# A change to a kernel

A Trainium2 kernel in raw Bass. Each change is traced through the code before it is run; then its result is given, and at the end why.

## The inputs

From the reference program:

~~~python
D_MODEL = 1024
BATCH = 1
SEQ = 1024
DEPTH = 2
GLA_HEADS = 4
GLA_DK = 64
GLA_DV = 128
GLA_GATE_RANK = 16
GLA_TAU = 16.0
GLA_CHUNK = 64
MLA_HEADS = 4
MLA_NOPE = 128
MLA_ROPE = 64
MLA_V = 128
MLA_Q_RANK = 256
MLA_KV_RANK = 128
ROPE_THETA = 10000.0
ATTN_BLOCK = 128
D_GLA = GLA_HEADS * GLA_DV
D_MLA = MLA_HEADS * MLA_V
D_MIX = D_GLA + D_MLA
D_FF = 4 * D_MODEL
N_MOD = 6
RMS_EPS = 1e-6
IN_SIZES = (GLA_HEADS * GLA_DK, GLA_HEADS * GLA_DK, D_GLA, D_GLA, GLA_GATE_RANK,
            MLA_Q_RANK, MLA_KV_RANK, MLA_ROPE)
D_IN = sum(IN_SIZES)
DEPTH_2 = 1
HEAD_DIM = 64
D_ATTN = D_MODEL // 2
N_HEADS = D_ATTN // HEAD_DIM
DILATED_GROUPS = ((128, 1), (512, 4), (2048, 16))
N_GROUPS = len(DILATED_GROUPS)
N_QKV = 3 * N_GROUPS * N_HEADS * HEAD_DIM
D_HYENA = D_MODEL // 2
HYENA_ORDER = 2
FILTER_EMB = 33
FILTER_WIDTH = 64
DECAY_TARGET = 1e-2
FAST_DECAY_PCT = 0.3
SLOW_DECAY_PCT = 1.5
N_IN = N_QKV + D_ATTN + 3 * D_HYENA + D_HYENA + 2 * D_MODEL
LN_EPS = 1e-5
def setup_inputs(seed=0):
    out = dict(first_inputs(seed))
    for name, value in second_inputs(seed + 1).items():
        if name != "x":
            out[name + "_2"] = value
    return out
def setup_inputs(seed=0):
    import zlib
    import numpy as np
    out = dict(_drawn_inputs(seed))
    spreads = {}
    factors = {'gla_out_norm': 7.305,
     'q_a_norm': 8.0,
     'kv_a_norm': 8.0,
     'q_norm_nope': 8.0,
     'k_norm_nope': 8.0,
     'q_norm_rope': 8.0,
     'k_norm_rope': 8.0,
     'b_ada_2': 54.908,
     'b_in_2': 64.0,
     'conv_b_2': 64.0,
     'filt_freq_2': 13.216,
     'filt_bias_2': 25.211,
     'w_proj_attn_2': 10.452,
     'b_out_2': 64.0,
     'ln_b_2': 5.907,
     'filt_b2_2': 2.941,
     'filt_b3_2': 4.241}
    for name, (base, spread) in spreads.items():
        noise = np.random.default_rng([zlib.crc32(name.encode()), seed]).standard_normal(out[name].shape)
        drawn = base * np.exp(spread * noise) if base else spread * noise
        out[name] = __import__('jax').numpy.asarray(drawn.astype(out[name].dtype))
    for name, factor in factors.items():
        out[name] = (out[name] * factor).astype(out[name].dtype)
    return out
~~~

## The kernel

This version passes the check below. Parts that the changes do not touch are left out, as marked.

~~~python
import math
from contextlib import ExitStack
from dataclasses import dataclass
import numpy as np
import concourse.bass as bass
from concourse import mybir
from concourse.alu_op_type import AluOpType as ALU
F = mybir.dt.float32
R = mybir.dt.float32r
I32 = mybir.dt.int32
U8 = mybir.dt.uint8
ACT = mybir.ActivationFunctionType
AX = mybir.AxisListType
P = 128
S = 1024
HS = 512
# ... lines 17 to 28 left out
HALF = (slice(0, HS), slice(HS, S))
# ... lines 30 to 33 left out
def vec_layout():
    at = 0
    def put(name, n):
        nonlocal at
        VCOLS[name] = at
        at += n
# ... lines 40 to 50 left out
    put("b_in_2", 72)
    put("conv_w", 36)
# ... lines 53 to 59 stand in the diff
    put("invf", 1)
    return at
# ... lines 62 to 65 left out
        self.sem, self.n, self.at = sem, 0, {}
        Signal.every.append(self)
    def next(self, *event, by=1):
        self.n += by
        self.at[event] = self.n
        return self.sem, by
# ... lines 72 to 74 left out
    def now(self):
        return self.sem, self.n
# ... lines 77 to 92 left out
TILE = 11.3
# ... lines 94 to 118 left out
def step_at(u, s):
    return project_at(4 * (u + 1)) + BUSY_TILE / 2 * s - 0.1
# ... lines 121 to 138 stand in the diff
def weight_plan():
    plan = [(("dft", cs, m), filter_tick(cs, m, 0)) for cs in range(2) for m in range(4)]
# ... lines 141 to 146 left out
    plan += [(("win2", tile), project_at(p)) for p, tile in enumerate(PROJECTED)]
# ... lines 148 to 160 left out
WEIGHTS = weight_plan()
TILE_OF = {}
# ... lines 163 to 165 left out
class Memory:
    def __init__(self, nc, top):
        def sb(ctx, name, shape, dt=F):
            return ctx.enter_context(nc.sbuf_tensor(name, shape, dt))
        self.PS = top.enter_context(nc.psum_tensor("PS", [P, 8, HS], F))
# ... lines 171 to 173 left out
        self.WL = sb(top, "WL", [P, 2, S], R)
        self.adab = sb(top, "adab", [P, 2, S])
# ... lines 176 to 182 left out
        self.cond = sb(top, "cond", [P, S])
# ... lines 184 to 187 left out
        with ExitStack() as c:
# ... lines 189 to 201 left out
            self.ft = sb(c, "ft", [P, 4, HS])
            self.fev = sb(c, "fev", [P, 2, HS])
# ... lines 204 to 209 stand in the diff
                self.VT = sb(c, "VT", [P, 8, HS])
            self.wol = [sb(mix, "wol0", [P, 4, S], R), sb(mix, "wol1", [P, 4, S], R)]
# ... lines 212 to 253 left out
        with ExitStack() as c:
# ... lines 255 to 261 left out
            with ExitStack() as c2:
# ... lines 263 to 268 left out
                self.nst = sb(c2, "nst", [P, 2])
                self.gh = sb(c2, "gh", [P, 2, HS])
# ... lines 271 to 282 stand in the diff
            self.tmp4 = sb(c, "tmp4", [P, 2, HS])
# ... lines 284 to 289 left out
def build(nc, D, out):
    Signal.every.clear()
    top = ExitStack()
    with top:
        m = Memory(nc, top)
        def signal(name):
            return Signal(top.enter_context(nc.semaphore(name)))
        PS, X, raw, WH, WL, QK, VT = m.PS, m.X, m.raw, m.WH, m.WL, m.QK, m.VT
        ident, ones, vecs, mod, mod1 = m.ident, m.ones, m.vecs, m.mod, m.mod1
        bank = [PS[:, b, :] for b in range(8)]
        MODS = [mod[:, 0:48], mod[:, 48:96], mod[:, 96:120]]
        t_eps = m.col[:, 0:1]
        def vc(name, i=0, rows=slice(0, P)):
            c = VCOLS[name] + i
            return vecs[rows, c:c + 1]
        def halves(ap):
            return ap.rearrange("p (a b) -> p a b", a=2)
        def by_block(ap, n=8):
            return ap.rearrange("p (n s) -> p n s", n=n)
        PE_OWN, ACT_OWN, DVE_OWN, POOL_OWN = signal("pe_own"), signal("act_own"), signal("dve_own"), signal("pool_own")
        CONST = signal("const_loaded")
        COL = signal("eps_column_set")
        W_RAW = [signal("weights_loaded_0"), signal("weights_loaded_1")]
        W_HI, W_LO, W_MM = signal("weights_high"), signal("weights_low"), signal("weights_multiplied")
# ... lines 314 to 321 left out
        DEC_IN, FI_PE, FI_DVE, FI_ACT, FI_POOL = (signal("decay_loaded"), signal("filter_pe"), signal("filter_dve"),
# ... lines 323 to 336 left out
        LS_PE, LS_ACT, LS_DVE, LS_POOL = signal("ln_pe"), signal("ln_act"), signal("ln_dve"), signal("ln_pool")
# ... lines 338 to 344 stand in the diff
        XB_IN = signal("x_back")
        FO_ACT, FO_DVE = signal("wout2_act"), signal("wout2_dve")
        FN_ACT, FN_DVE, FN_POOL, OUT = signal("final_act"), signal("final_dve"), signal("final_pool"), signal("out_stored")
        def source(key):
            if key[0] == "wout":
                _, l, part, two = key
                return D["wout"][l, 2 * two:2 * two + 2, :, HS * part:HS * part + HS].rearrange("m p k -> p m k")
# ... lines 352 to 359 stand in the diff
            for j, (key, _) in enumerate(WEIGHTS):
# ... lines 361 to 369 stand in the diff
                act.wait_ge(*W_RAW[j % 2][j])
# ... lines 371 to 378 stand in the diff
                                  ALU.subtract).then_inc(*W_LO.next(j))
        def weight_tile(j, k=8):
            return (WH[:, j % 2, :].rearrange("p (k m) -> p k m", k=k),
                    WL[:, j % 2, :].rearrange("p (k m) -> p k m", k=k))
        def ada_pool(pool):
            for k, (w, j, at) in enumerate(ADA):
# ... lines 385 to 395 left out
                src = D["w_ada"][w, j] if w < 2 else D["w_ada_2"][j]
# ... lines 397 to 399 left out
        def ada_dve(dve):
            for k, (w, j, at) in enumerate(ADA):
# ... lines 402 to 419 left out
                to = 8 if one == 32 else 0
# ... lines 421 to 423 left out
        def setup_sp(sp):
# ... lines 425 to 428 left out
            sp.dma_start(m.feat[:, :], D["feat"]).then_inc(*FE_IN.next(0, by=16))
            sp.dma_start(m.fw1[:, :], D["fw1"]).then_inc(*FE_IN.next(0, by=16))
            sp.dma_start(m.fw23[:, 0, :], D["fw2"]).then_inc(*FE_IN.next(0, by=16))
# ... lines 432 to 437 stand in the diff
                sp.dma_start(m.dec[:, nt, :], D["decay"][nt]).then_inc(*DEC_IN.next(0, by=16))
# ... lines 439 to 502 left out
        def filters_pe(pe):
            for cs, nt, at in FILTER_TICKS:
                yield FILTERS + 12 + at
                par, n4 = nt // 4, nt % 4
# ... lines 507 to 519 left out
        def filters_dve(dve):
            for cs, nt, at in FILTER_TICKS:
# ... lines 522 to 524 left out
                for o in range(2):
                    s = (2 * nt + o) % 4
                    dve.wait_ge(*FI_PE[cs, nt, o])
                    if 16 * cs + 2 * nt + o > 3:
                        was = (cs, nt - 2, o) if nt > 1 else (0, nt + 6, o)
# ... lines 530 to 533 left out
                if nt + cs == 0:
                    for o in range(2):
# ... lines 536 to 542 stand in the diff
                                  ALU.subtract).then_inc(*FI_DVE.next("low", (cs, nt, 0)))
# ... lines 544 to 561 left out
        def filter_spectra_pe(pe):
            for cs in range(2):
                for mt in range(4):
                    j = TILE_OF["dft", cs, mt][0]
                    wh, wl = weight_tile(j)
                    for nt in range(8):
                        yield filter_tick(cs, mt, nt)
                        par = nt // 4
                        if mt == 0:
# ... lines 571 to 577 stand in the diff
                        for w, r in ((wh, m.hh), (wh, m.hl), (wl, m.hh)):
# ... lines 579 to 760 left out
        def gemm_pe(pe, j, at, hi, lo, b, first, free, step=1.4):
            wh, wl = weight_tile(j)
            for k in range(8):
                yield at + step * k
                if k == 0:
                    pe.wait_ge(*W_LO[j])
                if first:
                    first(k)
                for hf in range(2):
                    if k == 0:
                        free(hf)
                    for w, r in ((wh, hi), (wh, lo), (wl, hi)):
                        mm = pe.matmul(bank[b + hf], w[:, k, :], r[:, k, HALF[hf]],
                                       start=k == 0 and w is wh and r is hi, stop=k == 7 and w is wl)
                    if k == 7:
                        mm.then_inc(*W_MM.next(*((j,) if hf else (j, "first half"))))
# ... lines 777 to 938 left out
        def gla_decays_dve(dve, l):
            for pr in range(2):
# ... lines 941 to 991 left out
                for g2 in range(4):
                    yield at + 67 + 2.5 * g2
                    dve.wait_ge(*GL_PE["update", l, pr, g2])
                    for x in range(2 if g2 < 3 else 1):
# ... lines 996 to 1000 left out
                        for hd in range(2):
# ... lines 1002 to 1005 left out
                            else:
                                step = dve.scalar_tensor_tensor(out=m.st[r, ch, :], in0=m.st[r, ch - 1, :],
# ... lines 1008 to 1136 left out
                    dve.tensor_tensor(x, x, m.vf[:, hd, HALF[hf]], ALU.mult).then_inc(*GL_DVE.next("gated", l, 2 * pr + hd, hf))
# ... lines 1138 to 1195 left out
            def put(lane, kind, hf, when=None, **more):
                if when is not None:
                    at[lane] = when
                u = Unit(lane, len(lanes[lane]), at[lane], kind, hf, **more)
                at[lane] += LONG[kind]
                lanes[lane].append(u)
                return u
# ... lines 1203 to 1739 left out
                dve.tensor_tensor(a, a, b, ALU.add).then_inc(*LS_DVE.next("pair", w, i))
# ... lines 1741 to 1771 left out
        m2 = MODS[2]
# ... lines 1773 to 1817 left out
        QB = [m.qb0[:, :], X2[:, 0, :]]
# ... lines 1819 to 1821 left out
        MB = [X[:, 3 + g, :] for g in range(3)]
        LB, DN = X[:, 6, :], X[:, 7, :]
# ... lines 1824 to 1832 left out
                yield from gemm_pe(pe, TILE_OF["win2", tile][0], project_at(p) + 0.3, m.hi3, m.lo3, 0,
                                   None if p else first, free, 1.45)
# ... lines 1835 to 1842 left out
                    act.wait_ge(*half_done(TILE_OF["win2", tile][0], hf))
# ... lines 1844 to 1868 left out
        BLOCKS = 96
# ... lines 1870 to 1964 left out
        def dilated_dve(dve):
# ... lines 1966 to 1971 left out
            for s in range(BLOCKS + 1):
                if s < BLOCKS:
# ... lines 1974 to 1987 left out
                    for hd in range(2):
                        slope = 2.0 ** -(2 * pr + hd + 1)
                        step = dve.scalar_tensor_tensor(out=SC[:, bk, hd, 0:w], in0=dt, scalar=-slope * DIL[g] * 8.0,
# ... lines 1991 to 2062 left out
                dve.tensor_tensor(Yb[:, pr, :], first, DN, ALU.mult).then_inc(*DA_DVE.next("pair", pr))
# ... lines 2064 to 2152 left out
        def rest_dve(dve):
            for n in range(20):
# ... lines 2155 to 2178 left out
                for hf in range(2):
# ... lines 2180 to 2184 left out
                    if n >= 16:
                        dve.wait_ge(*RE_DVE["conv", n - 4])
                    else:
# ... lines 2188 to 2216 stand in the diff
                    mm.then_inc(*HY_PE.next("turned", o, nt))
# ... lines 2218 to 2364 stand in the diff
                                act.wait_ge(*W_MM[TILE_OF["dft", 1, 3][1 + o], k8])
                            act.activation(m.zh[:, k8, :], m.Yf[:, k8, par, :], ACT.Copy).then_inc(
                                *HY_ACT.next("spread", o, par, k8))
        def inverse_dve(dve):
            for o in range(2):
# ... lines 2370 to 2391 stand in the diff
                    for j in range(4):
                        t = idft_tile(o, par, j)
                        wh, wl = weight_tile(t, 2)
                        for kk in range(2):
# ... lines 2396 to 2415 stand in the diff
                        mm.then_inc(*W_MM.next(t))
# ... lines 2417 to 2423 stand in the diff
                    sp.wait_ge(*HY_DVE["filtered", 1, 1, 3])
                    for hf in range(2):
                        sp.wait_ge(*GH_OUT[hf][71])
                for x in range(2):
# ... lines 2428 to 2436 stand in the diff
                yield proj_at(mt) + 3
# ... lines 2438 to 2441 left out
            for i in range(8):
# ... lines 2443 to 2445 left out
                act.activation(m.hi4[:, i, :], X[:, i, :], ACT.Copy).then_inc(*MG_ACT.next("high", 1, i))
        def merge_pe(pe):
# ... lines 2448 to 2454 stand in the diff
                        pe.wait_ge(*W_LO[j])
# ... lines 2456 to 2461 left out
                    for w, r in ((wh, m.hi4), (wh, m.lo4), (wl, m.hi4)):
                        for hf in range(2):
                            mm = pe.matmul(bank[b0 + 2 * (k // 4) + hf], w[:, k, :], r[:, k, HALF[hf]],
                                           start=k % 4 == 0 and w is wh and r is m.hi4, stop=k % 4 == 3 and w is wl)
# ... lines 2466 to 2478 stand in the diff
                    dve.wait_ge(*MG_ACT["sigmoid", mt, x])
                    dve.tensor_tensor(r, r, PS[:, b0 + 2 * x:b0 + 2 * x + 2, :], ALU.mult).then_inc(
# ... lines 2481 to 2496 left out
        def wout2_pe(pe):
            for n in range(8):
                def first(k):
# ... lines 2500 to 2506 stand in the diff
                yield wout2_at(n + 1) + 0.2
                if n == 0:
                    dve.wait_ge(*XB_IN[2])
# ... lines 2510 to 2516 stand in the diff
                        *FO_DVE.next("x", n, hf))
# ... lines 2518 to 2596 left out
        block.tensor(pe_program)
# ... lines 2598 to 2603 stand in the diff
    c["ident"] = np.eye(P, dtype=np.float32)
# ... lines 2605 to 2621 left out
    q, kk = r[:, None], np.arange(256)[None, :]
# ... lines 2623 to 2630 left out
    n = 2 * np.arange(512)[None, :] + np.arange(2)[:, None]
# ... lines 2632 to 2640 stand in the diff
    f = np.linspace(1e-4, 15, 16, dtype=f32)
# ... lines 2642 to 2650 left out
def arrange(x):
    d = constants()
    vec = np.zeros((P, NVEC), np.float32)
    def put(name, a):
        a = np.asarray(a).reshape(-1)
        if a.size < P:
            vec[:a.size, VCOLS[name]] = a
        else:
            n = a.size // P
            vec[:, VCOLS[name]:VCOLS[name] + n] = a.reshape(n, P).T
# ... lines 2661 to 2673 left out
    put("conv_b", x["conv_b_2"])
# ... lines 2675 to 2687 stand in the diff
    d["c_2"] = x["c_2"][0]
# ... lines 2689 to 2693 left out
        win.append(tiles(np.concatenate([m, kv, q, gq, gk, gv, go], axis=1)))
# ... lines 2695 to 2704 left out
    d["win2"] = tiles(x["w_in_2"][0])
    d["wout2"] = tiles(x["w_out_2"][0])
# ... lines 2707 to 2717 left out
    arrays, D = {}, {}
# ... lines 2719 to 2721 left out
        D[name] = nc.dram_tensor(f"in_{name}", a.shape, mybir.dt.from_np(a.dtype), kind="ExternalInput").ap()
    for name, shape in SCRATCH.items():
        D[name] = nc.dram_tensor(name, shape, F, kind="Internal").ap()
# ... lines 2725 to 2728 left out
~~~

## The check

Each version is built for the chip and then run in the instruction-level simulator with its race detector on. The run must end, and the outputs must be finite and agree with the reference within bounds. A version can fail by a data race, a semaphore race, a deadlock, NaN or inf, wrong values, a read of memory that it has not written, or a refusal by the build. The simulator fills memory that was never written with NaN and refuses most reads of bytes that still belong to an earlier tile. The race detector takes semaphore waits and drains, with what follows from them, as order. Queue order serves between TensorE's matmuls and transposes, except in the row-tile case below; on another engine it does not order a compute instruction's write after an earlier compute instruction's read, whatever the distance. It also counts as data races, when nothing orders them, two engines on one PSUM bank and 32-partition quadrant, reads included; two matmuls from different row tiles of one tiling mode into one bank and quadrant; and two Pool instructions in which different Q7 cores both read or both write the same 16 partitions, the cores being counted from each operand's start partition. A wait on an engine's compute instruction covers its earlier compute instructions. Most reads of SBUF or PSUM bytes last written under another tensor's name are refused, padding included.

## Change 1, to the kernel above

~~~diff
--- before.py
+++ after.py
@@ -53,7 +53,6 @@
     put("conv_b", 12)
     put("fb", 3)
     put("ffreq", 1)
-    put("fbias", 8)
     put("b_out", 8)
     put("ln_g", 8)
     put("ln_b", 8)
@@ -121,18 +120,22 @@
 def rest_at(n):
     return project_at(52 + min(n, 4)) + TILE * max(n - 4, 0)
 REST = rest_at(0)
-HYENA = rest_at(20) + 10
+HYENA = rest_at(20)
+SPECTRUM = 6.3
+ORDER = 98.5
 def turned_at(o, nt):
-    return HYENA + 175 * o + 1.5 * nt
+    if o == 0:
+        return rest_at(17) + 4 * nt
+    return inverse_at(0, 1, nt + 1) + 0.6 if nt < 4 else HYENA + ORDER + (3.0 if nt < 6 else 5.75) + 0.4 * (nt % 2)
 def spectrum_at(o, m, cs):
-    return HYENA + 175 * o + 14 + TILE / 2 * (2 * m + cs)
+    return HYENA + ORDER * o + SPECTRUM * (2 * m + cs)
 def inverse_at(o, par, j):
-    return HYENA + 175 * o + 84 + TILE / 2 * (4 * par + j) + 14 * par
-MERGE = HYENA + 360
+    return HYENA + ORDER * o + 8 * SPECTRUM + 0.5 + TILE / 2 * (4 * par + j)
+MERGE = inverse_at(1, 1, 4)
 def proj_at(m):
-    return MERGE + 16 + TILE * m
+    return MERGE + 0.3 + TILE * m
 def wout2_at(n):
-    return MERGE + 16 + 8 * TILE + 20 + TILE * n
+    return proj_at(8) + 18 + TILE * n
 FINAL = wout2_at(8) + 5
 PROJECTED = [t for u in range(12) for t in (4 * (u % 3) + u // 3, 12 + 4 * (u % 3) + u // 3, 24 + 4 * (u % 3) + u // 3, 56 + u)]
 PROJECTED += range(68, 72)
@@ -204,6 +207,7 @@
             self.fso = sb(c, "fso", [P, 2, 2, HS])
             self.ssa = sb(c, "ssa", [P, S])
             self.ssq = sb(c, "ssq", [P, HS])
+            self.low_in = [[sb(c, "tl0", [P, S]), sb(c, "tl1", [P, S])]]
         with ExitStack() as mix:
             with ExitStack() as c:
                 self.QK = sb(c, "QK", [P, 4, S])
@@ -271,12 +275,14 @@
             with ExitStack() as c2:
                 self.pad = sb(c2, "pad", [P, 2, S + 2])
         with ExitStack() as c:
+            self.Yf = sb(c, "Yf", [P, 8, 2, HS])
+            self.cb = sb(c, "cb", [P, 2, 2, 2, HS])
+            self.zc = sb(c, "zc", [P, 2, 2, HS])
+            self.p1 = sb(c, "p1", [P, 2, HS])
+            self.p2 = sb(c, "p2", [P, 2, HS])
             self.zh = sb(c, "zh", [P, 8, HS], R)
             self.zl = sb(c, "zl", [P, 8, HS], R)
-            self.Yf = sb(c, "Yf", [P, 8, 2, HS])
-            self.cb = sb(c, "cb", [P, 2, 2, 2, HS])
-            self.zc = sb(c, "zc", [P, 2, 2, 2, HS])
-            self.p2 = sb(c, "p2", [P, 2, HS])
+            self.low_in.append([self.cond, sb(c, "tl2", [P, S])])
         with ExitStack() as c:
             self.hi4 = sb(c, "hi4", [P, 8, S], R)
             self.lo4 = sb(c, "lo4", [P, 8, S], R)
@@ -338,7 +344,8 @@
         DI_IN, PJ_ACT, GH_OUT = signal("dist_loaded"), signal("project_act"), [signal("gate_stored_0"), signal("gate_stored_1")]
         DA_PE, DA_ACT, DA_DVE = signal("dilated_pe"), signal("dilated_act"), signal("dilated_dve")
         RE_ACT, RE_DVE = signal("rest_act"), signal("rest_dve")
-        HY_PE, HY_ACT, HY_DVE, HY_POOL = signal("hyena_pe"), signal("hyena_act"), signal("hyena_dve"), signal("hyena_pool")
+        HY_PE, HY_ACT, HY_DVE = signal("hyena_pe"), signal("hyena_act"), signal("hyena_dve")
+        W_TABLE, FBIAS_IN = signal("table_low"), signal("filter_bias_loaded")
         CB_IN = [signal("spectrum_loaded_0"), signal("spectrum_loaded_1")]
         R_IN = [signal("gates_loaded_0"), signal("gates_loaded_1")]
         MG_PE, MG_ACT, MG_DVE = signal("merge_pe"), signal("merge_act"), signal("merge_dve")
@@ -352,8 +359,18 @@
             if key[0] in ("win", "up", "down"):
                 return D[key[0]][key[1], key[2]]
             if key[0] == "dft":
-                return D["dft"][key[1] * 4 + key[2]]
+                return D["dft"][0, key[1] * 4 + key[2]]
+            if key[0] == "idft":
+                return D["idft"][0, key[1]]
             return D[key[0]][key[1]]
+        def is_table(j):
+            return WEIGHTS[j][0][0] in ("dft", "idft")
+        def table_low(j):
+            key = WEIGHTS[j][0]
+            src = D["dft"][1, key[1] * 4 + key[2]] if key[0] == "dft" else D["idft"][1, key[1]]
+            return m.low_in[0 if j < 8 else 1][j % 2], src
+        def low_ready(j):
+            return W_TABLE[j] if is_table(j) else W_LO[j]
         def split_time(j):
             return (WEIGHTS[j - 1][1] if j else 0.0) + 1
         def weights_sp(sp):
@@ -361,9 +378,15 @@
                 yield split_time(j - 2) + 3 if j > 1 else 1.0
                 if j > 1:
                     sp.wait_ge(*W_HI[j - 2])
-                    sp.wait_ge(*W_LO[j - 2])
+                    sp.wait_ge(*low_ready(j - 2))
                 to = raw[:, j % 2, :]
                 sp.dma_start(halves(to) if key[0] == "wout" else to, source(key)).then_inc(*W_RAW[j % 2].next(j, by=16))
+                if is_table(j):
+                    to, src = table_low(j)
+                    if j > 7 and not is_table(j - 2):
+                        sp.wait_ge(*DA_DVE["pair", 3])
+                        sp.wait_ge(*GH_OUT[1][71])
+                    sp.dma_start(to[:, :], src).then_inc(*W_RAW[j % 2].next(j, by=16))
         def weights_act(act):
             for j in range(len(WEIGHTS)):
                 yield split_time(j)
@@ -371,8 +394,12 @@
                 if j > 1:
                     act.wait_ge(*W_MM[j - 2])
                 act.activation(WH[:, j % 2, :], raw[:, j % 2, :], ACT.Copy).then_inc(*W_HI.next(j))
+                if is_table(j):
+                    act.activation(WL[:, j % 2, :], table_low(j)[0][:, :], ACT.Copy).then_inc(*W_TABLE.next(j))
         def weights_dve(dve):
             for j in range(len(WEIGHTS)):
+                if is_table(j):
+                    continue
                 yield split_time(j) + 1.3
                 dve.wait_ge(*W_HI[j])
                 dve.tensor_tensor(WL[:, j % 2, :], raw[:, j % 2, :], WH[:, j % 2, :].bitcast(F),
@@ -432,6 +459,7 @@
             sp.dma_start(m.fw23[:, 1, :], D["fw3"]).then_inc(*FE_IN.next(0, by=16))
             sp.dma_start(m.cond[:, :], D["c"].partition_broadcast(P)).then_inc(*COND_IN.next(0, by=16))
             sp.dma_start(m.w4[:, :, :, :].rearrange("p a b c -> p (a b c)"), D["fw4"]).then_inc(*W4_IN.next(0, by=16))
+            sp.dma_start(m.fso[0:1, 0, :, :], D["fbias"]).then_inc(*FBIAS_IN.next(0, by=16))
             yield 2.0
             sp.dma_start(m.lmf[:, :, :], D["lmask"]).then_inc(*LM_IN.next(0, by=16))
             for nt in range(8):
@@ -536,7 +564,11 @@
                         dve.wait_ge(*FI_PE["middle", o])
                         dve.wait_ge(*FI_DVE["both", o])
                         dve.tensor_tensor(m.ft[0:1, o, :], PS[0:1, 6 + o, :], m.dec[0:1, 0, :],
-                                          ALU.mult).then_inc(*FI_DVE.next("value", (0, 0, o)))
+                                          ALU.mult).then_inc(*FI_DVE.next("middle", o))
+                        dve.wait_ge(*FI_DVE["middle", o])
+                        dve.wait_ge(*FBIAS_IN[0])
+                        dve.tensor_tensor(m.ft[0:1, o, :], m.ft[0:1, o, :], m.fso[0:1, 0, o, :],
+                                          ALU.add).then_inc(*FI_DVE.next("value", (0, 0, o)))
                 yield FILTERS + 12 + at + 3
                 dve.wait_ge(*FI_ACT["high", (cs, nt, 0)])
                 dve.tensor_tensor(m.hl[:, nt, 0, :], m.ft[:, (2 * nt) % 4, :], m.hh[:, nt, 0, :].bitcast(F),
@@ -571,7 +603,7 @@
                             pe.wait_ge(*FI_DVE["low", (cs, nt, 0)])
                             pe.wait_ge(*FI_POOL["low", (cs, nt, 1)])
                         if nt == 0:
-                            pe.wait_ge(*W_LO[j])
+                            pe.wait_ge(*W_TABLE[j])
                         if nt % 4 == 0 and (cs or mt):
                             was = (cs, mt - 1) if mt else (0, 3)
                             pe.wait_ge(*(FI_DVE["sum", was, 1] if par else FI_ACT["even", was, 1]))
@@ -2188,29 +2220,30 @@
                         dve.wait_ge(*DA_DVE["pair", n])
                     dve.tensor_tensor(dst[:, HALF[hf]], dst[:, HALF[hf]], gt, ALU.mult).then_inc(
                         *RE_DVE.next("gate", n, hf))
-        PROD = halves(m.adab[:, 0, :])
         EVEN = [m.adab[:, 1, HALF[i]] for i in range(2)]
+        def spectrum_bank(o, cs, par):
+            return (0 if o else 4) + 2 * cs + par
+        def inverse_bank(o, par, ct):
+            return 4 * ((o + par) % 2) + ct
         def idft_tile(o, par, j):
             return TILE_OF["idft", 4 * par + j][o]
         def turned_bank(o, nt):
-            return (2 if o and nt < 4 else 4) + nt % 2
+            return (6 if o == 0 else 4 if nt > 3 else 0) + nt % 2
         def turned_pe(pe):
             for o in range(2):
                 for nt in range(8):
                     par, n4 = nt // 4, nt % 4
                     b = turned_bank(o, nt)
-                    yield turned_at(o, nt) + (4 * par if o else 0)
+                    yield turned_at(o, nt)
                     if o == 0 and nt == 0:
                         for i in range(4):
                             pe.wait_ge(*RE_DVE["conv", 4 + i])
+                        pe.wait_ge(*DA_ACT["out", 11, 1])
+                        pe.wait_ge(*DA_DVE["turned", BLOCKS - 1])
                     if o:
                         pe.wait_ge(*HY_DVE["filtered", 0, par, 3])
-                    if nt % 4 > 1:
+                    if nt % 4 > 1 or nt > 3 and not o:
                         pe.wait_ge(*HY_DVE["low", o, nt - 2])
-                    elif nt > 3 and not o:
-                        pe.wait_ge(*HY_DVE["low", o, nt - 2])
-                    elif not o:
-                        pe.wait_ge(*DA_ACT["spread sums", 11, 2])
                     for ct in range(4):
                         mm = pe.transpose(PS[:, b, ct * P:(ct + 1) * P], X[:, ct, par + 256 * n4:par + 256 * n4 + 255:2],
                                           ident[:, :])
@@ -2218,147 +2251,141 @@
         def turned_act(act):
             for o in range(2):
                 for nt in range(8):
-                    yield turned_at(o, nt) + (4 * (nt // 4) if o else 0) + 1
+                    yield turned_at(o, nt) + 0.7
                     act.wait_ge(*HY_PE["turned", o, nt])
                     if o:
                         act.wait_ge(*W_MM[idft_tile(0, 1, nt % 4)])
                     elif nt == 0:
-                        act.wait_ge(*W_MM[TILE_OF["win2", 55][0]])
-                        act.wait_ge(*RE_DVE["gate", 19, 1])
+                        act.wait_ge(*RE_DVE["conv", 15])
+                        act.wait_ge(*DA_DVE["pair", 3])
+                        for hf in range(2):
+                            act.wait_ge(*GH_OUT[hf][71])
                     act.activation(m.zh[:, nt, :], bank[turned_bank(o, nt)], ACT.Copy).then_inc(
                         *HY_ACT.next("high", o, nt))
         def turned_dve(dve):
             for o in range(2):
                 for nt in range(8):
-                    yield turned_at(o, nt) + (4 * (nt // 4) if o else 0) + 2
+                    yield turned_at(o, nt) + 1.4
                     dve.wait_ge(*HY_ACT["high", o, nt])
                     dve.tensor_tensor(m.zl[:, nt, :], bank[turned_bank(o, nt)], m.zh[:, nt, :].bitcast(F),
                                       ALU.subtract).then_inc(*HY_DVE.next("low", o, nt))
         def spectrum_pe(pe):
             for o in range(2):
-                for mt in range(4):
-                    for cs in range(2):
-                        j = TILE_OF["dft", cs, mt][1 + o]
-                        wh, wl = weight_tile(j)
-                        for nt in range(8):
-                            yield spectrum_at(o, mt, cs) + TILE / 2 / 8 * nt
-                            par = nt // 4
-                            if mt == 0 and cs == 0:
-                                pe.wait_ge(*HY_DVE["low", o, nt])
-                            if nt == 0:
-                                pe.wait_ge(*W_LO[j])
-                            if nt % 4 == 0:
-                                if mt:
-                                    pe.wait_ge(*(HY_DVE["sum", o, mt - 1, cs] if par else HY_ACT["even", o, mt - 1, cs]))
-                                elif o:
-                                    pe.wait_ge(*HY_DVE["filtered", 0, 0, 2 * cs + par])
-                                else:
-                                    pe.wait_ge(*RE_DVE["gated", 18 + cs, par])
-                            for w, r in ((wh, m.zh), (wh, m.zl), (wl, m.zh)):
-                                mm = pe.matmul(bank[2 * cs + par], w[:, nt, :], r[:, nt, :],
-                                               start=nt % 4 == 0 and w is wh and r is m.zh, stop=nt % 4 == 3 and w is wl)
-                            if mt == 3 and cs == 1:
-                                mm.then_inc(*W_MM.next(j, nt))
-                                W_MM.at[j,] = W_MM.n
-                            elif nt == 7:
-                                mm.then_inc(*W_MM.next(j))
+                order = [(0, cs, par) for par in range(2) for cs in range(2)]
+                order += [(mt, cs, par) for mt in range(1, 4) for cs in range(2) for par in range(2)]
+                for i, (mt, cs, par) in enumerate(order):
+                    j = TILE_OF["dft", cs, mt][1 + o]
+                    wh, wl = weight_tile(j)
+                    b = bank[spectrum_bank(o, cs, par)]
+                    for n4 in range(4):
+                        nt = 4 * par + n4
+                        yield HYENA + ORDER * o + SPECTRUM / 2 * (i + n4 / 4)
+                        if mt == 0 and cs == 0:
+                            pe.wait_ge(*HY_DVE["low", o, nt])
+                        if nt == 0:
+                            pe.wait_ge(*W_TABLE[j])
+                        if n4 == 0:
+                            if mt:
+                                pe.wait_ge(*(HY_DVE["sum", o, mt - 1, cs] if par else HY_ACT["even", o, mt - 1, cs]))
+                            elif o == 0:
+                                pe.wait_ge(*(HY_DVE["low", 0, 6 + par] if cs else DA_ACT["spread sums", 11, 2]))
+                            else:
+                                pe.wait_ge(*(HY_DVE["filtered", 0, 0, 2 + par] if cs else HY_DVE["low", 1, 2 + par]))
+                        for w, r in ((wh, m.zh), (wh, m.zl), (wl, m.zh)):
+                            mm = pe.matmul(b, w[:, nt, :], r[:, nt, :], start=n4 == 0 and w is wh and r is m.zh,
+                                           stop=n4 == 3 and w is wl)
+                        if mt == 3 and cs == 1:
+                            mm.then_inc(*W_MM.next(j, nt))
+                            W_MM.at[j,] = W_MM.n
+                        elif nt == 7:
+                            mm.then_inc(*W_MM.next(j))
+        def spectrum_end(o, mt, cs):
+            return spectrum_at(o, mt, cs) + SPECTRUM * (1.5 if mt + cs == 0 else 1)
         def spectrum_act(act):
             for o in range(2):
                 for mt in range(4):
                     for cs in range(2):
-                        yield spectrum_at(o, mt, cs) + TILE / 2 + 0.5
+                        yield spectrum_end(o, mt, cs) + 0.5
                         act.wait_ge(*W_MM[TILE_OF["dft", cs, mt][1 + o]])
                         if mt:
                             act.wait_ge(*HY_DVE["sum", o, mt - 1, cs])
                         elif o:
                             act.wait_ge(*HY_DVE["sum", 0, 3, cs])
-                        act.activation(EVEN[cs], bank[2 * cs], ACT.Copy).then_inc(*HY_ACT.next("even", o, mt, cs))
+                        else:
+                            act.wait_ge(*RE_DVE["gate", 19, 1])
+                        act.activation(EVEN[cs], bank[spectrum_bank(o, cs, 0)], ACT.Copy).then_inc(
+                            *HY_ACT.next("even", o, mt, cs))
         def spectrum_dve(dve):
             for o in range(2):
                 for mt in range(4):
-                    z = mt % 2
                     for cs in range(2):
-                        yield spectrum_at(o, mt, cs) + TILE / 2 + 1.2
-                        odd = bank[2 * cs + 1]
+                        yield spectrum_end(o, mt, cs) + 1.2
+                        odd = bank[spectrum_bank(o, cs, 1)]
                         dve.wait_ge(*HY_ACT["even", o, mt, cs])
-                        if 4 * o + mt > 1 and cs == 0:
-                            was = (o, mt - 2) if mt > 1 else (0, mt + 2)
-                            dve.wait_ge(*HY_POOL["product", was])
-                            dve.wait_ge(*HY_DVE["product", was])
-                        dve.tensor_tensor(m.zc[:, z, cs, 0, :], odd, EVEN[cs], ALU.add)
+                        if 4 * o + mt and cs == 0:
+                            dve.wait_ge(*HY_DVE["product", (o, mt - 1) if mt else (0, 3)])
+                        dve.tensor_tensor(m.zc[:, cs, 0, :], odd, EVEN[cs], ALU.add)
                         a, b = (EVEN[cs], odd) if cs == 0 else (odd, EVEN[cs])
-                        dve.tensor_tensor(m.zc[:, z, cs, 1, :], a, b, ALU.subtract).then_inc(
-                            *HY_DVE.next("sum", o, mt, cs))
+                        dve.tensor_tensor(m.zc[:, cs, 1, :], a, b, ALU.subtract).then_inc(*HY_DVE.next("sum", o, mt, cs))
         def product_at(o, mt):
-            return spectrum_at(o, mt, 1) + TILE / 2 + 2
-        def product_parts(mt):
-            c, z = m.cb[:, mt % 2], m.zc[:, mt % 2]
-            return c[:, 0, :, :], c[:, 1, :, :], z[:, 0, :, :], z[:, 1, :, :]
+            return spectrum_end(o, mt, 1) + (5 if mt == 3 else 2)
         def product_pool(pool):
             for o in range(2):
                 for mt in range(4):
-                    cr, csn, z0, z1 = product_parts(mt)
                     n = 4 * o + mt
-                    yield product_at(*((o, mt - 2) if mt > 1 else (0, mt + 2))) + 8.5 if n > 1 else HYENA - 2
+                    yield product_at(*((o, mt - 2) if mt > 1 else (0, mt + 2))) + 10 if n > 1 else HYENA - 0.2
                     if n > 1:
-                        pool.wait_ge(*HY_DVE["real", (o, mt - 2) if mt > 1 else (0, mt + 2)])
+                        pool.wait_ge(*HY_DVE["multiplied", (o, mt - 2) if mt > 1 else (0, mt + 2)])
                     else:
                         for i in range(2):
                             pool.wait_ge(*FS_OUT[i][1, 3])
                         pool.wait_ge(*W_MM[TILE_OF["win2", 55][0]])
-                        pool.wait_ge(*RE_DVE["gate", 19, 1])
                     pool.dma_start(m.cb[:, mt % 2], D["sp_c"][o, mt]).then_inc(*CB_IN[mt % 2].next(n, by=16))
-                    yield product_at(o, mt)
-                    pool.wait_ge(*CB_IN[mt % 2][n])
-                    pool.wait_ge(*HY_DVE["sum", o, mt, 1])
-                    if n:
-                        pool.wait_ge(*HY_DVE["imaginary", (o, mt - 1) if mt else (0, 3)])
-                    pool.tensor_tensor(PROD, z0, csn, ALU.mult).then_inc(*HY_POOL.next("cross", o, mt))
-                    yield product_at(o, mt) + 8
-                    pool.wait_ge(*HY_DVE["real", (o, mt)])
-                    if o:
-                        pool.wait_ge(*HY_ACT["spread", 0, 1, mt])
-                        pool.wait_ge(*HY_DVE["spread", 0, 1, mt])
-                    pool.tensor_tensor(m.Yf[:, mt, 0, :], z0[:, 0, :], z0[:, 1, :], ALU.add)
-                    pool.tensor_tensor(m.Yf[:, mt, 1, :], z0[:, 0, :], z0[:, 1, :], ALU.subtract).then_inc(
-                        *HY_POOL.next("product", (o, mt)))
         def product_dve(dve):
             for o in range(2):
                 for mt in range(4):
-                    cr, csn, z0, z1 = product_parts(mt)
-                    n = 4 * o + mt
+                    real, imag = m.cb[:, mt % 2, 0, :, :], m.cb[:, mt % 2, 1, :, :]
+                    z0, z1 = m.zc[:, 0, :, :], m.zc[:, 1, :, :]
                     at = product_at(o, mt)
                     yield at
-                    dve.wait_ge(*CB_IN[mt % 2][n])
+                    dve.wait_ge(*CB_IN[mt % 2][4 * o + mt])
+                    if mt + o == 0:
+                        dve.wait_ge(*W_MM[TILE_OF["win2", 55][0]])
                     dve.wait_ge(*HY_DVE["sum", o, mt, 1])
-                    dve.tensor_tensor(m.p2[:, :, :], z1, csn, ALU.mult).then_inc(*HY_DVE.next("minus", (o, mt)))
-                    yield at + 0.5
+                    dve.tensor_tensor(m.p1[:, :, :], z1, imag, ALU.mult).then_inc(*HY_DVE.next("minus", (o, mt)))
+                    dve.tensor_tensor(m.p2[:, :, :], z0, imag, ALU.mult).then_inc(*HY_DVE.next("cross", (o, mt)))
+                    yield at + 1.2
                     dve.wait_ge(*HY_DVE["minus", (o, mt)])
-                    dve.tensor_tensor(z1, z1, cr, ALU.mult).then_inc(*HY_DVE.next("z1", (o, mt)))
-                    yield at + 4
-                    dve.wait_ge(*HY_POOL["cross", o, mt])
-                    dve.tensor_tensor(z0, z0, cr, ALU.mult).then_inc(*DVE_OWN.next())
-                    dve.wait_ge(*DVE_OWN.now())
-                    dve.tensor_tensor(z0, z0, m.p2[:, :, :], ALU.subtract).then_inc(*HY_DVE.next("real", (o, mt)))
-                    yield at + 5
+                    dve.tensor_tensor(z1, z1, real, ALU.mult).then_inc(*HY_DVE.next("z1", (o, mt)))
+                    dve.wait_ge(*HY_DVE["cross", (o, mt)])
+                    dve.tensor_tensor(z0, z0, real, ALU.mult).then_inc(*HY_DVE.next("multiplied", (o, mt)))
+                    yield at + 2.4
                     dve.wait_ge(*HY_DVE["z1", (o, mt)])
-                    dve.tensor_tensor(z1, z1, PROD, ALU.add).then_inc(*HY_DVE.next("imaginary", (o, mt)))
-                    yield at + 6
+                    dve.tensor_tensor(z1, z1, m.p2[:, :, :], ALU.add).then_inc(*HY_DVE.next("imaginary", (o, mt)))
+                    dve.wait_ge(*HY_DVE["multiplied", (o, mt)])
+                    dve.tensor_tensor(z0, z0, m.p1[:, :, :], ALU.subtract).then_inc(*HY_DVE.next("real", (o, mt)))
+                    yield at + 3.6
+                    if o:
+                        for k8 in (mt, 4 + mt):
+                            dve.wait_ge(*HY_ACT["spread", 0, 1, k8])
                     dve.wait_ge(*HY_DVE["imaginary", (o, mt)])
-                    if o:
-                        dve.wait_ge(*HY_ACT["spread", 0, 1, 4 + mt])
                     dve.tensor_tensor(m.Yf[:, 4 + mt, 0, :], z1[:, 0, :], z1[:, 1, :], ALU.subtract)
-                    dve.tensor_tensor(m.Yf[:, 4 + mt, 1, :], z1[:, 0, :], z1[:, 1, :], ALU.add).then_inc(
+                    dve.tensor_tensor(m.Yf[:, 4 + mt, 1, :], z1[:, 0, :], z1[:, 1, :], ALU.add)
+                    dve.wait_ge(*HY_DVE["real", (o, mt)])
+                    dve.tensor_tensor(m.Yf[:, mt, 0, :], z0[:, 0, :], z0[:, 1, :], ALU.add)
+                    dve.tensor_tensor(m.Yf[:, mt, 1, :], z0[:, 0, :], z0[:, 1, :], ALU.subtract).then_inc(
                         *HY_DVE.next("product", (o, mt)))
         def spread_inverse_at(o, par, j):
-            return inverse_at(o, par, j) - 4 - (6 if par else 0)
+            if par:
+                return inverse_at(o, 1, j) - 8
+            return inverse_at(o, 0, 0) + (-1.5, 1.6, 3.0, 15.0)[j]
         def inverse_act(act):
             for o in range(2):
                 for par in range(2):
                     for j in range(4):
                         for k8 in (j, 4 + j):
-                            yield spread_inverse_at(o, par, j) + 0.5 * (k8 > 3)
-                            act.wait_ge(*(HY_POOL if k8 < 4 else HY_DVE)["product", (o, j)])
+                            yield spread_inverse_at(o, par, j) + 0.7 * (k8 > 3) - 0.7
+                            act.wait_ge(*HY_DVE["product", (o, j)])
                             if par:
                                 act.wait_ge(*W_MM[idft_tile(o, 0, j)])
                             else:
@@ -2370,22 +2397,19 @@
                 for par in range(2):
                     for j in range(4):
                         for k8 in (j, 4 + j):
-                            yield spread_inverse_at(o, par, j) + 0.5 * (k8 > 3) + 0.7
+                            yield spread_inverse_at(o, par, j) + 0.7 * (k8 > 3)
                             dve.wait_ge(*HY_ACT["spread", o, par, k8])
                             dve.tensor_tensor(m.zl[:, k8, :], m.Yf[:, k8, par, :], m.zh[:, k8, :].bitcast(F),
                                               ALU.subtract).then_inc(*HY_DVE.next("spread", o, par, k8))
                     for ct in range(4):
-                        yield inverse_at(o, par, 3) + TILE / 2 + 1.3 * ct
+                        yield inverse_at(o, par, 4) + 0.75 * ct
                         zp = X[:, ct, par::2]
                         gp = X[:, 4 + ct, par::2] if o == 0 else X2[:, ct, par::2]
                         if ct == 0:
                             dve.wait_ge(*W_MM[idft_tile(o, par, 3)])
-                            if o:
-                                dve.wait_ge(*RE_DVE["gate", 19, 1])
-                        dve.scalar_tensor_tensor(out=zp, in0=zp, scalar=vc("fbias", 4 * o + ct), in1=bank[4 * par + ct],
-                                                 op0=ALU.mult, op1=ALU.add).then_inc(*HY_DVE.next("biased", o, par, ct))
-                        dve.wait_ge(*HY_DVE["biased", o, par, ct])
-                        dve.tensor_tensor(zp, zp, gp, ALU.mult).then_inc(*HY_DVE.next("filtered", o, par, ct))
+                            dve.wait_ge(*RE_DVE["gate", 19, 1])
+                        dve.tensor_tensor(zp, bank[inverse_bank(o, par, ct)], gp, ALU.mult).then_inc(
+                            *HY_DVE.next("filtered", o, par, ct))
         def inverse_pe(pe):
             for o in range(2):
                 for par in range(2):
@@ -2396,20 +2420,20 @@
                             yield inverse_at(o, par, j) + TILE / 4 * kk
                             k8 = j + 4 * kk
                             if kk == 0:
-                                pe.wait_ge(*W_LO[t])
+                                pe.wait_ge(*W_TABLE[t])
                             pe.wait_ge(*HY_DVE["spread", o, par, k8])
+                            if j + kk == 0:
+                                if par:
+                                    pe.wait_ge(*HY_DVE["sum", o, 3, 1])
+                                elif o:
+                                    pe.wait_ge(*HY_DVE["filtered", 0, 1, 3])
+                                    pe.wait_ge(*HY_DVE["low", 1, 7])
+                                else:
+                                    for n in (18, 19):
+                                        pe.wait_ge(*RE_DVE["gated", n, 1])
                             for ct in range(4):
-                                if j == 0 and kk == 0:
-                                    if par:
-                                        pe.wait_ge(*(HY_DVE["low", o, 7]))
-                                        if o:
-                                            pe.wait_ge(*HY_DVE["filtered", 0, 1, 3])
-                                        else:
-                                            pe.wait_ge(*DA_ACT["out", 11, 1])
-                                    else:
-                                        pe.wait_ge(*HY_DVE["sum", o, 3, 1])
                                 cc = slice(ct * P, (ct + 1) * P)
-                                b = bank[4 * par + ct]
+                                b = bank[inverse_bank(o, par, ct)]
                                 pe.matmul(b, m.zh[:, k8, cc], wh[:, kk, :], start=j == 0 and kk == 0, stop=False)
                                 pe.matmul(b, m.zh[:, k8, cc], wl[:, kk, :], start=False, stop=False)
                                 mm = pe.matmul(b, m.zl[:, k8, cc], wh[:, kk, :], start=False, stop=j == 3 and kk == 1)
@@ -2417,7 +2441,7 @@
         R_SLOT = [X2[:, 2 * i:2 * i + 2, :] for i in range(2)]
         def merge_sp(sp):
             for mt in range(8):
-                yield proj_at(mt - 2) + 14 if mt > 1 else MERGE
+                yield proj_at(mt - 2) + 14 if mt > 1 else MERGE + 3
                 if mt > 1:
                     sp.wait_ge(*MG_DVE["merged", mt - 2])
                 else:
@@ -2428,9 +2452,12 @@
                     sp.dma_start(R_SLOT[mt % 2][:, x, :], D["sp_r"][8 * x + mt]).then_inc(*R_IN[mt % 2].next(mt, by=16))
         def merge_act(act):
             for i in range(8):
-                yield MERGE + 2 * i
-                if i == 0:
-                    act.wait_ge(*HY_DVE["filtered", 1, 1, 3])
+                if i < 4:
+                    yield MERGE - 5 + 0.9 * i
+                    act.wait_ge(*HY_DVE["spread", 1, 1, 7])
+                else:
+                    yield MERGE + 0.8 + 0.9 * (i - 4)
+                    act.wait_ge(*HY_DVE["filtered", 1, 1, i - 4])
                 act.activation(m.hi4[:, i, :], Yb[:, i, :] if i < 4 else X[:, i - 4, :], ACT.Copy).then_inc(
                     *MG_ACT.next("high", 0, i))
             for mt in range(8):
@@ -2448,7 +2475,7 @@
             for mt in range(8):
                 j = TILE_OF["proj", mt][0]
                 wh, wl = weight_tile(j)
-                b0 = 4 * (mt % 2)
+                b0 = 4 * ((mt + 1) % 2)
                 for k in range(8):
                     yield proj_at(mt) + 1.4 * k
                     if k == 0:
@@ -2466,13 +2493,13 @@
                 mm.then_inc(*W_MM.next(j))
         def merge_dve(dve):
             for i in range(8):
-                yield MERGE + 2 * i + 1
+                yield MERGE + (-4 + 0.9 * i if i < 4 else 3.2 + 1.2 * (i - 4))
                 dve.wait_ge(*MG_ACT["high", 0, i])
                 dve.tensor_tensor(m.lo4[:, i, :], Yb[:, i, :] if i < 4 else X[:, i - 4, :], m.hi4[:, i, :].bitcast(F),
                                   ALU.subtract).then_inc(*MG_DVE.next("low", 0, i))
             for mt in range(8):
                 yield proj_at(mt + 1) + 0.2
-                b0 = 4 * (mt % 2)
+                b0 = 4 * ((mt + 1) % 2)
                 dve.wait_ge(*W_MM[TILE_OF["proj", mt][0]])
                 for x in range(2):
                     r = halves(R_SLOT[mt % 2][:, x, :])
@@ -2500,7 +2527,7 @@
                     pe.wait_ge(*MG_DVE["low", 1, k])
                 def free(hf):
                     pe.wait_ge(*(FO_DVE["scaled", n - 2, hf] if n > 1 else MG_DVE["gated", 6, 1]))
-                yield from gemm_pe(pe, TILE_OF["wout2", n][0], wout2_at(n), m.hi4, m.lo4, 2 * (n % 2),
+                yield from gemm_pe(pe, TILE_OF["wout2", n][0], wout2_at(n), m.hi4, m.lo4, 4 + 2 * (n % 2),
                                    first if n == 0 else None, free)
         def wout2_dve(dve):
             for n in range(8):
@@ -2510,7 +2537,7 @@
                 for hf in range(2):
                     dve.wait_ge(*half_done(TILE_OF["wout2", n][0], hf))
                     t, x, acc = m.tmp4[:, hf, :], X[:, n, HALF[hf]], m.sa4[:, HALF[hf]]
-                    dve.tensor_scalar(t, bank[2 * (n % 2) + hf], vc("b_out", n), m2[:, 16 + n:17 + n], ALU.add,
+                    dve.tensor_scalar(t, bank[4 + 2 * (n % 2) + hf], vc("b_out", n), m2[:, 16 + n:17 + n], ALU.add,
                                       ALU.mult).then_inc(*FO_DVE.next("scaled", n, hf))
                     dve.wait_ge(*FO_DVE["scaled", n, hf])
                     dve.scalar_tensor_tensor(out=x, in0=x, scalar=ALPHA, in1=t, op0=ALU.mult, op1=ALU.add).then_inc(
@@ -2598,6 +2625,10 @@
         block.vector(dve_program)
         block.scalar(act_program)
         block.gpsimd(pool_program)
+def two_parts(table):
+    part, power = np.frexp(table)
+    high = np.ldexp(np.round(part * 2048) / 2048, power)
+    return np.stack([high, table - high]).astype(np.float32)
 def constants():
     c = {}
     r = np.arange(P)
@@ -2632,9 +2663,10 @@
     kf = 2 * np.arange(512) + 1
     ph = (n[:, :, None] * kf[None, None, :]) % 4096 * (math.pi / 2048)
     dft = np.stack([np.cos(ph), np.sin(ph)])
-    c["dft"] = dft.reshape(2, 2, 4, P, 4, P).transpose(0, 4, 3, 1, 2, 5).reshape(8, P, S).astype(np.float32)
+    c["dft"] = dft.reshape(2, 2, 4, P, 4, P).transpose(0, 4, 3, 1, 2, 5).reshape(8, P, S)
+    c["dft"] = two_parts(c["dft"])
     inv = dft.transpose(1, 0, 3, 2).reshape(2, 2, 4, P, 512) / 1024.0
-    c["idft"] = inv.transpose(0, 2, 3, 1, 4).reshape(8, P, S).astype(np.float32)
+    c["idft"] = two_parts(inv.transpose(0, 2, 3, 1, 4).reshape(8, P, S))
     f32 = np.float32
     t = np.linspace(0.0, 1.0, S, dtype=f32)
     w = (f32(2.0 * math.pi) * np.arange(S, dtype=f32) / f32(S)).astype(f32)
@@ -2675,13 +2707,13 @@
     for i in range(3):
         vec[:64, VCOLS["fb"] + i] = x[f"filt_b{i + 1}_2"][0]
     put("ffreq", x["filt_freq_2"])
-    put("fbias", x["filt_bias_2"])
     put("b_out", x["b_out_2"])
     put("ln_g", x["ln_g_2"])
     put("ln_b", x["ln_b_2"])
     invf = (np.float32(10000.0) ** (-np.arange(0, 64, 2, dtype=np.float32) / np.float32(64))).astype(np.float32)
     vec[:, VCOLS["invf"]] = np.tile(invf, 4)
     d["vecs"] = vec
+    d["fbias"] = x["filt_bias_2"].reshape(1, 2, HS)
     d["xT"] = np.ascontiguousarray(x["x"][0].T)
     d["pos"] = x["positions"][0]
     d["c"] = x["c"][0]
~~~

### Trace

1. Hunks in order.
- `fbias` leaves the vector table.
- Hyena times change: `SPECTRUM`, `ORDER`, `turned_at`, `inverse_at`, `MERGE`.
- Memory: `tl0`/`tl1` join the filter scope. The Hyena scope is reordered to Yf, cb, zc (halved), p1, p2, zh, zl, tl2. `cond` becomes a staging slot.
- Signals: `W_TABLE` and `FBIAS_IN` are added, `HY_POOL` is removed.
- Weights: DFT tables arrive as two DRAM parts, and ACT writes both WH and WL.
- The filter bias is loaded into `fso` and added to the first filter row.
- Turned, spectrum and inverse get new banks, and Pool's part of the products moves to DVE.
- Merge starts earlier; proj and wout2 swap banks.
- Host: `two_parts`, and `fbias` as (1, 2, 512).

2. Hyena scope size. Before: zh 16K, zl 16K, Yf 32K, cb 16K, zc 16K, p2 4K = 100K. After: 32 + 16 + 8 + 4 + 4 + 16 + 16 + 4 = 100K. There is no growth. The filter scope grows by 8K; its total cannot be formed from the printed lines.

3. Table weights. Does the second DMA confuse the semaphore? Both `W_RAW[j % 2].next(j, by=16)` calls record the same event, so `at[j]` ends at the sum. ACT waits for that total, hence for both transfers. SP reloads raw only after `W_HI[j - 2]` and `low_ready(j - 2)`, and `W_TABLE[j-2]` also frees the low slot. ACT writes WL after `W_MM[j - 2]`. DVE skips the tables, and PE waits for `W_TABLE` in all three consumers. Closed.

4. First Hyena tables. For j > 7 whose j-2 is no table (two tiles), SP waits for `DA_DVE["pair", 3]` and `GH_OUT[1][71]`. Could `cond` still be read? The adaptation work on DVE is far earlier, and a wait on a DVE instruction covers its earlier ones. Could tl2 lie over gate half 0, whose store is not waited for here? tl2 sits 96K to 100K into the scope. The lines placing `gh` are partly left out, so the overlap cannot be shown. This remains an unproved risk.

5. Numbers of the tables. `two_parts` keeps about 11 bits in high and puts the rest in low; high plus low is the table. `D["dft"][0, ...]` and `[1, ...]` match the stacked shape. The products wh·zh, wh·zl and wl·zh remain.

6. Bias. Previously `zp*fbias + bank`; now the bias is added to filter tap 0, whose spectrum is constant, so convolution returns bias·z. Row order is o, then channel, matching `4 * o + ct`. The add waits for `FI_DVE["middle", o]` and `FBIAS_IN[0]`, and still raises `value`. Could the spectra write `fso` before this read? Their results need PE, which waits for `FI_DVE["low", (cs, nt, 0)]`, later on DVE. Closed.

7. Turned, o=0: banks 6, 7. nt 0 waits for `DA_ACT["out", 11, 1]` and `DA_DVE["turned", 95]`; nt 2 to 7 wait for low nt-2. zh is at 64K to 80K. ACT waits for conv 15, pair 3 and both GH_OUT signals before writing it, and zl follows `high`. Closed for the printed readers.

8. Spectrum, o=0: banks 4 to 7. cs 0 waits for the spread sums; cs 1 waits for low 6 and low 7, the last readers of banks 6 and 7. o=1: banks 0 to 3. Bank 0 waits for low (1,2), bank 1 for low (1,3), banks 2 and 3 for filtered (0,0,2) and (0,0,3). Later mt wait for even or sum. Each cs has its own bank, so interleaving cs groups clears no other group's bits.

9. Inverse banks: (0,0) 0-3, (0,1) 4-7, (1,0) 4-7, (1,1) 0-3. (0,0) waits for gated 18 and 19. Par 1 waits for sum (o,3,1), which follows both even copies. (1,0) waits for filtered (0,1,3) and low (1,7). Turned (1, nt<4) uses 0, 1 after filtered (0,0,3); nt>3 uses 4, 5 after filtered (0,1,3). Closed.

10. Does the DVE queue block itself? sum (0,1,0) is at HYENA + 18.9 + 1.2 = 20.1 and waits for product (0,0). product_at(0,0) = 12.6 + 2 = 14.6, last part 18.2, before 20.1. For mt 3, sum is at 45.3 and product (0,2) ends at 43.4. Good.

11. ACT in o=1: the dft(0,1) split is at 98.5 + 6.3 + 1 = 105.8 and waits for dft(0,0), whose second half needs high (1,7). That is at 98.5 + 5.75 + 0.4 + 0.7 = 105.35, earlier. PE issues turned (1,7) at 104.65 and the half at 104.8. No cycle.

12. DVE inverse: par 1 spreads follow filtered (o,0,3) in the generator, though their time is smaller. Filtered needs only par 0 matmuls, so this costs time without a cycle.

13. Products. z1 is overwritten after `minus`, z0 after `cross`, p2 is read after `cross`, p1 after `multiplied`. The next sum waits for product, so zc, p1 and p2 are free. cb reload waits for `multiplied`, behind both cb reads. Yf in o=1 waits for ACT spreads; DVE's own earlier Yf reads are covered through low (1,7), PE, even and sum. No Pool compute remains.

14. cb, zc, p1 and p2 lie within 32K to 64K, Yf within 0 to 32K. The cb load and the first product wait for `W_MM` of win2 55; zc and Yf follow PE work behind it. EVEN waits for gate 19.

15. Merge: hi4 lies over Yf, and its first write waits for DVE spread (1,1,7), the last Yf reader. Items 4 to 7 wait for filtered (1,1,i-4). Proj 0 uses 4-7, proj 1 uses 0-3 after low (0,7). wout2 starts in 4-7 after gated (6,1), which is proj 6 in 4-7. Closed.

16. Forecast: no printed place leads to a fault. The riskiest access is the DMA into tl2 and `cond`, closed by `DA_DVE["pair", 3]` and `GH_OUT[1][71]` as far as shown; next are tl0/tl1 against the later mix tensors, placed in lines left out. A pass is expected, with a data race as the leading alternative.

Verdict before the run: it passes the check (chance of passing: 70 in 100).

### Result

The version passed the check. It also gave the right result on a Trainium2 chip.

## Why change 1 passed

A near version failed with a data race:

~~~text
RaceCondition: Single-core race (core 0)
WRITE(adab) without proper synchronization with prior op READ(adab) which is DVE instruction #3019, but this WRITE is only synchronized with DVE instructions through #3017.
Prior Instruction I-27363 : DVE TensorTensor wait:S[rest_dve]>=29 out=[dt.float32@X2_set+3072:[[4096, 128], [1, 512]]] in=[dt.float32@X2_set+3072:[[4096, 128], [1, 512]], dt.float32@adab_set+1024:[[2048, 128], [1, 512]]] op=AluOpType.mult  update:S[rest_dve]++1
[cut]
~~~

From that version to this one:

~~~diff
--- before.py
+++ after.py
@@ -2301,5 +2301,5 @@
                             mm.then_inc(*W_MM.next(j))
         def spectrum_end(o, mt, cs):
-            return spectrum_at(o, mt, cs) + SPECTRUM
+            return spectrum_at(o, mt, cs) + SPECTRUM * (1.5 if mt + cs == 0 else 1)
         def spectrum_act(act):
             for o in range(2):
@@ -2312,4 +2312,6 @@
                         elif o:
                             act.wait_ge(*HY_DVE["sum", 0, 3, cs])
+                        else:
+                            act.wait_ge(*RE_DVE["gate", 19, 1])
                         act.activation(EVEN[cs], bank[spectrum_bank(o, cs, 0)], ACT.Copy).then_inc(
                             *HY_ACT.next("even", o, mt, cs))
@@ -2353,15 +2355,15 @@
                     dve.tensor_tensor(m.p1[:, :, :], z1, imag, ALU.mult).then_inc(*HY_DVE.next("minus", (o, mt)))
                     dve.tensor_tensor(m.p2[:, :, :], z0, imag, ALU.mult).then_inc(*HY_DVE.next("cross", (o, mt)))
-                    yield at + 2.4
+                    yield at + 1.2
                     dve.wait_ge(*HY_DVE["minus", (o, mt)])
                     dve.tensor_tensor(z1, z1, real, ALU.mult).then_inc(*HY_DVE.next("z1", (o, mt)))
                     dve.wait_ge(*HY_DVE["cross", (o, mt)])
                     dve.tensor_tensor(z0, z0, real, ALU.mult).then_inc(*HY_DVE.next("multiplied", (o, mt)))
-                    yield at + 4.8
+                    yield at + 2.4
                     dve.wait_ge(*HY_DVE["z1", (o, mt)])
                     dve.tensor_tensor(z1, z1, m.p2[:, :, :], ALU.add).then_inc(*HY_DVE.next("imaginary", (o, mt)))
                     dve.wait_ge(*HY_DVE["multiplied", (o, mt)])
                     dve.tensor_tensor(z0, z0, m.p1[:, :, :], ALU.subtract).then_inc(*HY_DVE.next("real", (o, mt)))
-                    yield at + 7.2
+                    yield at + 3.6
                     if o:
                         for k8 in (mt, 4 + mt):
~~~

The delicate access is the first write of `EVEN`, which is the second row of `adab`. The old `turned_act` waited for `RE_DVE["gate", 19, 1]` before its first copy, ahead of every ACT even copy. Change 1 weakens that early wait to `RE_DVE["conv", 15]`, so zh can be filled before the last gates are done. The gates then need protection at their own bytes: for o=0, mt=0, `spectrum_act` now has `act.wait_ge(*RE_DVE["gate", 19, 1])` in front of the copy to `EVEN[cs]`.

The near version lacks that `else` branch. Its message names a DVE multiply on `X2_set+3072` that reads `adab_set+1024`, 512 elements: the bytes of `EVEN[0]`. The shape fits the gate multiply of n=19, hf 0. The writer is not named; it is likely the ACT copy "even" (0, 0, 0), known to follow DVE only through #3017 while the read is #3019. Waiting for the later hf 1 gate covers both halves.

The rule is the checker's: a write on another engine needs a wait that covers the earlier read. The shifted times in the other hunks place instructions but order nothing between engines.

The trace in hindsight. Step 14 decided it, in one clause: "EVEN waits for gate 19". It did not note that the old early gate wait had gone from `turned_act`, and step 16 put the greatest risk on tl2 and `cond` instead.

Step 12 is false in "though their time is smaller": relative to `inverse_at(o, 0, 4)` the par 1 spreads start at -8, -2.35, 3.3 and 8.95, while the last filtered is at 2.25, so only j = 0 and 1 are earlier. Step 13 is false in "behind both cb reads": four multiplies read cb, and `multiplied` is the last.

Steps 4, 7, 14 and 16 leaned on left-out readers or placements, step 11 on the left-out weight plan. The pass settles the doubts on tl2 against `gh`, on tl0/tl1 and on the filter scope's space.

To carry over. When a change weakens an early wait so that one buffer can be filled sooner, list every later write that relied on it, on that engine or another, and check that each buffer still being read elsewhere, here the `adab` row reused as `EVEN`, still has a wait that covers the last reader.
